# A change to a kernel

A Trainium2 kernel in Tile. Each change is traced through the code before it is run; then its result is given, and at the end why.

## The inputs

From the reference program:

~~~python
D_MODEL = 1024
BATCH = 1
SEQ = 512
DEPTH = 2
N_MIXERS = 2
D_PLE = 256
D_FF = 2816
RMS_EPS = 1e-6
SSD_EXPAND = 2
SSD_D_INNER = SSD_EXPAND * D_MODEL
SSD_HEAD_DIM = 64
SSD_HEADS = SSD_D_INNER // SSD_HEAD_DIM
SSD_GROUPS = 8
SSD_D_STATE = 128
SSD_CONV = 5
SSD_CHUNK = 128
SSD_BC = SSD_GROUPS * SSD_D_STATE
SSD_CONV_DIM = SSD_D_INNER + 4 * SSD_BC
SSD_IN_DIM = SSD_D_INNER + SSD_CONV_DIM + 2 * SSD_HEADS
GRID_W = 64
NA_HEAD_DIM = 64
NA_HEADS = D_MODEL // NA_HEAD_DIM
NA_WIN_ROWS = 8
NA_WIN_COLS = 16
NA_QBLOCK_COLS = 16
NA_KBLOCK_COLS = NA_QBLOCK_COLS + NA_WIN_COLS
NA_RPB_ROWS = 2 * NA_WIN_ROWS - 1
NA_RPB_COLS = 2 * NA_WIN_COLS - 1
N_SSD_LAYERS = (DEPTH + 1) // 2
N_NA_LAYERS = DEPTH // 2
kernel_name = "bidir_hybrid_ssd_natten_macaron"
~~~

The reference program's inputs, by name, type and shape:

~~~text
x: float32 [1, 512, 1024]
p: float32 [2, 1, 512, 256]
ffn1_norm: float32 [2, 1024]
ffn1_w_gu: float32 [2, 1024, 5632]
ffn1_w_down: float32 [2, 2816, 1024]
mix_norm: float32 [2, 1024]
ffn2_norm: float32 [2, 1024]
ffn2_w_gu: float32 [2, 1024, 5632]
ffn2_w_down: float32 [2, 2816, 1024]
ple_norm: float32 [2, 1024]
ple_w_gate: float32 [2, 1024, 1024]
ple_w_proj: float32 [2, 256, 1024]
ple_post_norm: float32 [2, 1024]
ssd_w_in: float32 [1, 1024, 8256]
ssd_conv_w: float32 [1, 5, 6144]
ssd_conv_b: float32 [1, 6144]
ssd_dt_bias: float32 [1, 2, 32]
ssd_a_log: float32 [1, 2, 32]
ssd_d: float32 [1, 32]
ssd_norm: float32 [1, 2048]
ssd_w_out: float32 [1, 2048, 1024]
na_w_qkv: float32 [1, 1024, 3072]
na_q_norm: float32 [1, 64]
na_k_norm: float32 [1, 64]
na_rpb: float32 [1, 16, 15, 31]
na_w_out: float32 [1, 1024, 1024]
~~~

## The kernel

This version passes the check below. Parts that the changes do not touch are left out, as marked.

~~~python
from contextlib import ExitStack
import concourse.bass as bass
import concourse.tile as tile
from concourse import mybir
from concourse._compat import with_exitstack
F32 = mybir.dt.float32
F32R = mybir.dt.float32r
I32 = mybir.dt.int32
AF = mybir.ActivationFunctionType
ALU = mybir.AluOpType
AX = mybir.AxisListType
P = 128
T = 512
D = 1024
KD = D // P
DEPTH = 2
FF = 2816
NF = FF // P
FIRST = ((0, 6), (6, 10), (10, 14), (14, 18), (18, 22))
OTHERS = ((0, 4), (4, 8), (8, 12), (12, 16), (16, 22))
HT = T // 2
EPS = 1e-6
NH = 32
NG = 8
NC = T // P
NEG = -1.0e30
SCRATCH = 1024
FILL = 12288 - 10016
C_G1, C_GM, C_G2, C_GP, C_GQ = 0, 16, 32, 48, 64
C_SN = 80
C_D = 96
C_CW = 112
C_CB = 352
C_DTB, C_NQ, C_NK = 400, 401, 402
C_N = 403
M_LE, M_GE, M_GT, M_LT, M_ID, M_BLK, M_SEL = 0, 128, 256, 384, 512, 640, 768
M_N = 896
KC0 = (0, 8, 24, 32)
VAR = (0, 1, 1, 2)
def ffn_order(chunks):
    for f in range(chunks[0][1]):
        yield "plain", f
    for c in range(1, len(chunks)):
        a, b = chunks[c]
        blocks = [(p, i) for p in range(a // 2, b // 2) for i in range(7)]
        d = 0
        for n, (p, i) in enumerate(blocks):
            yield "block", p, i
            while d < KD and (d + 1) * len(blocks) <= KD * (n + 1):
                yield "down", c - 1, d
                d += 1
    yield "between",
    for d in range(KD):
        yield "down", len(chunks) - 1, d
@with_exitstack
def trunk(ctx, tc, A, out):
    nc = tc.nc
    v, s, g, te, sy = nc.vector, nc.scalar, nc.gpsimd, nc.tensor, nc.sync
    cp = ctx.enter_context(tc.tile_pool(name="cp", bufs=1))
    sp = ctx.enter_context(tc.tile_pool(name="sp", bufs=12))
    fp = ctx.enter_context(tc.tile_pool(name="fp", bufs=1))
    v.memset(fp.tile([P, FILL // 4], F32, name="fill")[:, :1], 0.0)
    wp = ctx.enter_context(tc.tile_pool(name="wp", bufs=4))
    bp = ctx.enter_context(tc.tile_pool(name="bp", bufs=1))
    ps = ctx.enter_context(tc.tile_pool(name="ps", bufs=2, space=bass.MemoryType.PSUM))
    dp = ctx.enter_context(tc.tile_pool(name="dp", bufs=1, space=bass.MemoryType.DRAM))
    uid = [0]
    def nm(t):
        uid[0] += 1
        return f"{t}{uid[0]}"
    def sm(shape, dt=F32):
        return sp.tile([P] + list(shape), dt, name=nm("sm"), tag="sm", bufs=12)
    def slot(tag, bufs):
        return lambda dt=F32: bp.tile([P, T], dt, name=nm(tag), tag=tag, bufs=bufs)
    hs, t2, sc, sq = slot("hs", 8), slot("t2", 7), slot("sc", 15), slot("sq", 4)
    def md(dt=F32):
        return bp.tile([P, 2, T], dt, name=nm("md"), tag="md", bufs=24)
    def xa(dt=F32R):
        return md(dt)
    def rt():
        return bp.tile([P, T], F32, name=nm("rt"), tag="rt", bufs=3)
    def bank(tag, bufs):
        return ps.tile([P, T], F32, name=nm("ps"), tag=tag, bufs=bufs)
    mm_bank = lambda: bank("mm", 5)
    px_bank = lambda: bank("px", 3)
    cst = cp.tile([P, C_N], F32, name="cst")
    h = [hs() for _ in range(KD)]
    msk = cp.tile([P, M_N], F32, name="msk")
    ones_d = cp.tile([P, P], F32, name="ones_d")
    v.memset(ones_d, 1.0 / D)
    idle = ps.tile([P, T], F32, name="idle", tag="px", bufs=3)
    for _ in range(14):
        te.matmul(out=idle[:, :P], lhsT=ones_d, rhs=ones_d, start=True, stop=True)
    warm = cp.tile([P, 1], F32, name="warm")
    ident = msk[:, M_ID:M_ID + P]
    def col(i):
        return cst[:, i:i + 1]
    def park(k):
        hd = dp.tile([P, T], F32, name=nm("hd"))
        sy.dma_start(out=hd, in_=h[k])
        h[k] = None
        return hd
    def fetch(k, hd):
        h[k] = hs()
        sy.dma_start(out=h[k], in_=hd)
# ... lines 106 to 113 left out
                def ahead(p, i_):
                    if i_ == 0:
                        yield "g", [gw[p - plain // 2, x, y] for x, y in ((1, 0), (0, 0), (1, 1), (0, 1))]
                    yield "s", (p, i_)
# ... lines 118 to 149 left out
    loads = [x for what, a in todo if what in "gu"
             for x in (zip(a, ("wr", "wr", "md", "md")) if what == "g" else [(a, "wr")])]
    todo = iter(todo)
    raws, ready, splits, group, blocks = [], [], [], [], {}
    waiting = {"wr": 0, "md": 0}
    def load_unit():
        src, tag = loads.pop(0)
        raw = wp.tile([P, 1024], F32, name=nm("wr"), tag="wr", bufs=4) if tag == "wr" else wide()
        n = src.shape[-1]
        sy.dma_start(out=raw[:, :n], in_=src)
        raws.append((raw, n, tag))
        waiting[tag] += 1
    def take():
        if not raws:
            load_unit()
        raw, n, tag = raws.pop(0)
        waiting[tag] -= 1
        return raw, n
    def top_up():
        while loads and waiting[loads[0][1]] < {"wr": 3, "md": 2}[loads[0][1]]:
            load_unit()
    def split_raw(raw, n):
        hi = wp.tile([P, 1024], F32R, name=nm("wh"), tag="wh", bufs=3)
        splits.append(s.copy(out=hi[:, :n], in_=raw[:, :n]))
        lo = wp.tile([P, 1024], F32R, name=nm("wl"), tag="wl", bufs=3)
        v.tensor_sub(out=lo[:, :n], in0=raw[:, :n], in1=hi[:, :n])
        ready.append((hi, lo))
    def wide():
        return md().rearrange("p a b -> p (a b)")
    def prep_next():
        item = next(todo, None)
        if item is None:
            return False
        what, a = item
        if what == "u":
# ... lines 185 to 204 left out
        top_up()
        return True
    def unit(last=False):
        while (not last or not ready) and len(ready) < 3 and prep_next():
            pass
        return ready.pop(0)
    def ahead(norm):
        with tc.issue_after(norm.ss.last.ins):
            for _ in range(4):
                prep_next()
    def part(xp, x, cols):
        return xp[x][:, cols] if isinstance(xp, tuple) else xp[:, x, cols]
    def gemm(pt, w, pairs, first=True, last=True, off=0, cols=slice(0, T), behind=False):
        hi, lo = w
        n = len(pairs)
        for k, xp in enumerate(pairs):
            sl = slice((off + k) * P, (off + k + 1) * P)
            m = te.matmul(out=pt, lhsT=hi[:, sl], rhs=part(xp, 0, cols), start=first and k == 0, stop=False)
            if behind and k == 0:
                tc.keep_in_program_order(m)
            te.matmul(out=pt, lhsT=hi[:, sl], rhs=part(xp, 1, cols), start=False, stop=False)
            gemm.last = te.matmul(out=pt, lhsT=lo[:, sl], rhs=part(xp, 0, cols), start=False,
                                  stop=last and k == n - 1)
    def side_by_side(pts, pairs, mid=None, at=4):
        ws = [unit() for _ in pts]
        k = len(pairs) - 1
        for pt, w in zip(pts, ws):
# ... lines 232 to 237 left out
        for pt, w in zip(pts, ws):
            gemm(pt, w, pairs[k:], first=False, off=k)
        if mid and at > k:
            mid()
    def split(dst, src, gain):
        if gain is None:
            cast = s.copy(out=dst[:, 0, :], in_=src)
            v.tensor_sub(out=dst[:, 1, :], in0=src, in1=dst[:, 0, :])
        else:
            cast = s.activation(out=dst[:, 0, :], in_=src, func=AF.Copy, scale=gain)
            v.scalar_tensor_tensor(out=dst[:, 1, :], in0=src, scalar=gain, in1=dst[:, 0, :],
                                   op0=ALU.mult, op1=ALU.subtract)
        return cast
    def newton_rsqrt(m, y, a):
        v.tensor_scalar(out=y.bitcast(I32), in0=m.bitcast(I32), scalar1=1, scalar2=None, op0=ALU.arith_shift_right)
        v.tensor_scalar(out=y.bitcast(I32), in0=y.bitcast(I32), scalar1=-1, scalar2=0x5F3759DF,
                        op0=ALU.mult, op1=ALU.add)
        for _ in range(3):
            v.tensor_mul(out=a, in0=y, in1=y)
            v.scalar_tensor_tensor(out=a, in0=a, scalar=-0.5, in1=m, op0=ALU.mult, op1=ALU.mult)
            last = v.scalar_tensor_tensor(out=y, in0=a, scalar=1.5, in1=y, op0=ALU.add, op1=ALU.mult)
        return last
    class SumSq:
        def __init__(self):
            self.acc = None
        def add(self, src, fast=False):
            q = sq()
            s.activation(out=q, in_=src, func=AF.Square)
            if self.acc is None:
                self.acc = q
            else:
                (v if fast else g).tensor_add(out=self.acc, in0=self.acc, in1=q)
        def rsqrt(self, scale=1.0, eps=EPS):
            pt = px_bank()
            te.matmul(out=pt, lhsT=ones_d, rhs=self.acc, start=True, stop=True)
            m, a, y = sc(), sc(), rt()
            v.tensor_scalar(out=m, in0=pt, scalar1=scale, scalar2=eps, op0=ALU.mult, op1=ALU.add)
            newton_rsqrt(m, y, a)
            return y
        def begin(self, scale=1.0, eps=EPS):
            pt = px_bank()
            for c in range(NC):
                te.matmul(out=pt[:, c:c + 1], lhsT=self.acc[:, c * P:(c + 1) * P], rhs=ones_d[:, :1],
                          start=True, stop=True)
            m, a, self.y = sm([NC]), sm([NC]), sm([NC])
            v.tensor_scalar(out=m, in0=pt[:, :NC], scalar1=scale, scalar2=eps, op0=ALU.mult, op1=ALU.add)
            self.last = newton_rsqrt(m, self.y, a)
        def end(self):
            pt = px_bank()
            for c in range(NC):
                te.matmul(out=pt[:, c * P:(c + 1) * P], lhsT=self.y[:, c:c + 1].to_broadcast([P, P]), rhs=ident,
                          start=True, stop=True)
            r = rt()
            s.copy(out=r, in_=pt)
            return r
    class Norm:
        def __init__(self, gain, alloc=xa):
            self.gain = gain
            self.alloc = alloc
            self.ss = SumSq()
            self.pairs = []
        def prep(self, k, count=True):
            pr = self.alloc()
            self.last_cast = split(pr, h[k], col(self.gain + k))
            self.pairs.append(pr)
            if count:
                self.count(k)
        def count(self, k, fast=False):
            self.ss.add(h[k], fast=fast or k == KD - 1)
        def factor(self):
            return self.ss.rsqrt()
        def begin(self, half=False):
            if half:
                self.ss.begin(4.0, 4.0 * EPS)
            else:
                self.ss.begin()
        def end(self):
            return self.ss.end()
    def ffn(norm, nxt, between=None, first=None, at=4):
        R = [None]
        mids = {}
        held = []
        def mid():
            norm.begin()
            ahead(norm)
# ... lines 323 to 354 left out
        def activate(f, pg, pu):
            gm = t2()
            v.tensor_mul(out=gm, in0=pg, in1=R[0])
            s.activation(out=gm, in_=gm, func=AF.Silu)
            um = t2()
            v.tensor_mul(out=um, in0=pu, in1=R[0])
            v.tensor_mul(out=um, in0=um, in1=gm)
            m = md(F32R)
            split(m, um, None)
            mids[f] = m
        xs = [[None] * 4 for _ in range(7)]
        x11 = []
        def sc_r():
            return bp.tile([P, T], F32R, name=nm("sc"), tag="sc", bufs=15)
# ... lines 369 to 389 left out
            def room():
                if kk < 3:
                    return sc_r(), sc_r()
                m = md(F32R)
                return m[:, 0, :], m[:, 1, :]
# ... lines 395 to 418 left out
            def add(to, other):
                v.tensor_add(out=k[to], in0=pt, in1=k[other])
# ... lines 421 to 449 left out
        def halve(hl, x, c):
            x = x.rearrange("p (j t) -> p j t", j=2)
            s.copy(out=hl[0][:, :, c], in_=x)
            v.tensor_sub(out=hl[1][:, :, c], in0=x, in1=hl[0][:, :, c])
        made, left = None, [0, 1, 2, 3]
# ... lines 455 to 489 left out
        pp = []
# ... lines 491 to 502 left out
        def finish():
            r3 = ss.end()
            for n in range(KD):
                pp[n] = (pp[n], r3)
        yield pp, (lambda: ss.begin(4.0, 4.0 * EPS)), finish
    def ple(l, norm, pp, nxt):
        halves = (slice(0, T // 2), slice(T // 2, T))
        def gate(n, pt, R, cs):
            if isinstance(pp[n], tuple):
                p_, r3 = pp[n]
                tc.keep_in_program_order(
                    v.scalar_tensor_tensor(out=p_, in0=p_, scalar=col(C_GQ + 8 * l + n), in1=r3, op0=ALU.mult,
                                           op1=ALU.mult))
                pp[n] = p_
            u = t2()[:, cs]
            v.tensor_mul(out=u, in0=pt, in1=R[:, cs])
            s.activation(out=u, in_=u, func=AF.Tanh)
            v.scalar_tensor_tensor(out=u, in0=u, scalar=1.0, in1=pp[n][:, cs], op0=ALU.add, op1=ALU.mult)
            v.tensor_add(out=h[n][:, cs], in0=h[n][:, cs], in1=u)
        R = None
        for n in range(KD):
# ... lines 524 to 537 left out
            if n == 1:
                R = norm.end()
# ... lines 540 to 544 left out
    def ssd(norm, nxt):
        ccw = cp.tile([P, 288], F32, name="ccw")
        v.tensor_scalar(out=ccw, in0=cst[:, C_CW:C_CW + 288], scalar1=0.5, scalar2=None, op0=ALU.mult)
        ea = cp.tile([P, 64], F32, name="ea")
        sy.dma_start(out=ea, in_=A["alog"].to_broadcast([P, 64]))
        tc.keep_in_program_order(s.activation(out=ea, in_=ea, func=AF.Exp))
        ones_t = cp.tile([P, P], F32, name="ones_t")
        v.memset(ones_t, 1.0)
        hk = list(h)
        hd = [park(k) for k in range(KD)]
        ptd = mm_bank()
        gemm(ptd, unit(), norm.pairs)
        norm.begin()
        pt0, w0 = mm_bank(), unit()
        gemm(pt0, w0, norm.pairs[:5], last=False)
        R = norm.end()
        gemm(pt0, w0, norm.pairs[5:], first=False, off=5)
        keep = md()
        dtk = keep[:, 0, :].rearrange("p (c k) -> p c k", c=NC)
        cum = keep[:, 1, :256].rearrange("p (d c h) -> p d c h", d=2, c=NC)
        dte = keep[:, 1, 256:].rearrange("p (d c h) -> p d c h", d=2, c=NC)
        cdec = cp.tile([P, 3, 2, 32], F32, name="cdec")
        crow = dp.tile([2, NH, T], F32, name="crow")
        vrow = dp.tile([2, NH, T], F32, name="vrow")
# ... lines 569 to 572 left out
        for k in range(KD):
            t = t2()
            v.scalar_tensor_tensor(out=t, in0=hk[k], scalar=col(norm.gain + k), in1=R, op0=ALU.mult, op1=ALU.mult)
            xn.append(md(F32R))
            split(xn[k], t, None)
        def steps():
            c4 = lambda ap: ap.rearrange("p (c k) -> p c k", c=NC)
            pt = px_bank()
            for c in range(NC):
                te.transpose(out=pt[:, c * 64:(c + 1) * 64], in_=zf[:64, c * P:(c + 1) * P], identity=ident[:64, :64])
            z, e, q, acc = [sc()[:, :256] for _ in range(4)]
            s.copy(out=z, in_=pt[:, :256])
            v.scalar_tensor_tensor(out=e, in0=z, scalar=-1.0, in1=z, op0=ALU.mult, op1=ALU.max)
            s.activation(out=e, in_=e, func=AF.Exp, scale=-1.0)
            v.tensor_scalar(out=q, in0=e, scalar1=2.0, scalar2=None, op0=ALU.add)
            v.reciprocal(out=q, in_=q)
            g.tensor_mul(out=e, in0=e, in1=q)
            g.tensor_mul(out=q, in0=e, in1=e)
            v.tensor_scalar(out=acc, in0=q, scalar1=1.0 / 15, scalar2=None, op0=ALU.mult)
            for i in (13, 11, 9, 7, 5, 3):
                v.scalar_tensor_tensor(out=acc, in0=acc, scalar=1.0 / i, in1=q, op0=ALU.add, op1=ALU.mult)
            v.scalar_tensor_tensor(out=acc, in0=acc, scalar=1.0, in1=e, op0=ALU.add, op1=ALU.mult)
            v.tensor_scalar(out=z, in0=z, scalar1=0.0, scalar2=None, op0=ALU.max)
            v.scalar_tensor_tensor(out=dtk[:, :, :64], in0=c4(acc), scalar=2.0, in1=c4(z), op0=ALU.mult, op1=ALU.add)
            v.scalar_tensor_tensor(out=dtk[:, :, 64:], in0=dtk[:, :, :64], scalar=-1.0,
                                   in1=ea.unsqueeze(1).to_broadcast([P, NC, 64]), op0=ALU.mult, op1=ALU.mult)
            pc = px_bank()
            for i, (mk, o) in enumerate(((M_LE, 64), (M_GE, 96), (M_GT, 64), (M_LT, 96))):
                te.matmul(out=pc[:, i * P:(i + 1) * P], lhsT=msk[:, mk:mk + P], rhs=dtk[:, :, o:o + 32],
                          start=True, stop=True)
            s.copy(out=keep[:, 1, :256], in_=pc[:, :256])
            s.activation(out=keep[:, 1, 256:], in_=pc[:, 256:], func=AF.Exp)
            pz = px_bank()
            te.matmul(out=pz[:, :256], lhsT=ones_t, rhs=dtk[:, :, 64:128], start=True, stop=True)
            for st in range(3):
                for dr in range(2):
                    c = st if dr == 0 else 3 - st
                    s.activation(out=cdec[:, st, dr, :], in_=pz[:, c * 64 + dr * 32:c * 64 + dr * 32 + 32], func=AF.Exp)
            v.tensor_mul(out=dte, in0=dte, in1=dtk[:, :, :64].rearrange("p c (d h) -> p d c h", d=2))
            v.tensor_scalar(out=dtk[:, :, 64:], in0=dtk[:, :, :64], scalar1=1.0e-37, scalar2=None, op0=ALU.max)
            s.activation(out=dtk[:, :, 64:], in_=dtk[:, :, 64:], func=AF.Ln)
            pr = px_bank()
            rowt = sc()
            for dr in range(2):
                te.transpose(out=pr[:, dr * P:(dr + 1) * P], in_=keep[:, 1, dr * P:(dr + 1) * P], identity=ident)
            s.copy(out=rowt[:, :256], in_=pr[:, :256])
            s.activation(out=rowt[:, 256:], in_=pr[:, :256], func=AF.Exp)
            for dr in range(2):
                for c in range(NC):
                    sy.dma_start(out=crow[dr, :, c * P:(c + 1) * P], in_=rowt[c * 32:(c + 1) * 32, dr * P:(dr + 1) * P])
                    sy.dma_start(out=vrow[dr, :, c * P:(c + 1) * P],
                                 in_=rowt[c * 32:(c + 1) * 32, 256 + dr * P:256 + (dr + 1) * P])
        ydram = dp.tile([16, P, T], F32, name="ydram")
        ss = SumSq()
        def conv(src, ct, dst, raw):
            if raw:
                xb = t2()
                v.tensor_mul(out=xb, in0=src, in1=R)
                src = xb
            a = t2()
            w = lambda j: ccw[:, j * 48 + ct:j * 48 + ct + 1]
            s.activation(out=a, in_=src, func=AF.Identity, scale=w(2), bias=ccw[:, 240 + ct:241 + ct])
            for j in (0, 1, 3, 4):
                o = j - 2
                lo, hi = max(0, -o), T - max(0, o)
                v.scalar_tensor_tensor(out=a[:, lo:hi], in0=src[:, lo + o:hi + o], scalar=w(j), in1=a[:, lo:hi],
                                       op0=ALU.mult, op1=ALU.add)
            th = t2()
            s.activation(out=th, in_=a, func=AF.Tanh)
            v.scalar_tensor_tensor(out=dst, in0=th, scalar=1.0, in1=a, op0=ALU.add, op1=ALU.mult)
        def project(gi):
            bt, ct_, xt, zt = md(), md(), md(), md()
            cts = (16 + gi, 32 + gi, 24 + gi, 40 + gi, 2 * gi, 2 * gi + 1)
            dsts = (bt[:, 0], bt[:, 1], ct_[:, 0], ct_[:, 1], xt[:, 0], xt[:, 1])
            for i in range(8):
                raw = gi == 0 and i < 3
                if gi == 0 and i == 0:
                    pt = pt0
                else:
                    pt = mm_bank()
                    gemm(pt, unit(), norm.pairs if raw else xn)
                if gi > 1 and i == 0:
                    yield
                if i < 6:
                    conv(pt, cts[i], dsts[i], raw)
                else:
                    th = t2()
                    s.activation(out=th, in_=pt, func=AF.Tanh, scale=0.5)
                    v.scalar_tensor_tensor(out=zt[:, i - 6, :], in0=th, scalar=1.0, in1=pt, op0=ALU.add, op1=ALU.mult)
                yield bt, ct_, xt, zt
        def bc4(ap):
            return ap.unsqueeze(2).to_broadcast([P, 4, 64])
        def f4(ap):
            return ap.rearrange("p (a b) -> p a b", a=4)
        cs = lambda c: slice(c * P, (c + 1) * P)
        def expo(gi, j):
            hd, dr = 4 * gi + j // 2, j % 2
            cb = hs()
            sy.dma_start(out=cb, in_=crow[dr, hd:hd + 1, :].to_broadcast([P, T]))
            e = sc()
            for c in range(NC):
                s.activation(out=e[:, cs(c)], in_=cb[:, cs(c)], func=AF.Relu, scale=-1.0,
                             bias=cum[:, dr, c, hd:hd + 1])
            for c in range(NC):
                s.activation(out=e[:, cs(c)], in_=e[:, cs(c)], func=AF.Exp, scale=-1.0,
                             bias=dtk[:, c, 64 + dr * 32 + hd:65 + dr * 32 + hd])
            return e
        def scan(gi, bt, ct_, xt, zt, e0):
            h0 = 4 * gi
            es = [e0]
            def masked(j):
                g.tensor_mul(out=es[j], in0=es[j], in1=cbm[j % 2])
                if j % 2:
                    g.tensor_add(out=es[j - 1], in0=es[j - 1], in1=es[j])
            tok = []
            for c in range(NC):
                pt = px_bank() if c < 3 else mm_bank()
                for i, src in enumerate((xt[:, 0], xt[:, 1], bt[:, 0], bt[:, 1])):
                    te.transpose(out=pt[:, cs(i)], in_=src[:, cs(c)], identity=ident)
                if c % 2 == 0:
                    tk = md()
                copied[:] = [s.copy(out=tk[:, c % 2, :], in_=pt)]
                tok.append(tk[:, c % 2, :])
            if gi == NG - 1:
                yield
            cbm = []
            for dr in range(2):
                pt = px_bank()
                for c in range(NC):
                    te.matmul(out=pt[:, cs(c)], lhsT=bt[:, dr, cs(c)], rhs=ct_[:, dr, cs(c)], start=True, stop=True)
                m = sc()
                mk = (M_LE, M_GE)[dr]
                v.tensor_mul(out=m.rearrange("p (c q) -> p c q", c=NC), in0=pt.rearrange("p (c q) -> p c q", c=NC),
                             in1=msk[:, mk:mk + P].unsqueeze(1).to_broadcast([P, NC, P]))
                cbm.append(m)
            es.append(expo(gi, 1))
            yield
            xds = []
            for st in range(3):
                xd = sc()
                for dr in range(2):
                    c = st if dr == 0 else 3 - st
                    dl = slice(dr * 256, (dr + 1) * 256)
                    g.tensor_mul(out=f4(xd[:, dl]), in0=f4(tok[c][:, :256]), in1=bc4(dte[:, dr, c, h0:h0 + 4]))
                xds.append(xd)
            masked(0)
            masked(1)
            es.append(expo(gi, 2))
            masked(2)
            yield
            final = gi == NG - 1
            es.append(expo(gi, 3))
            masked(3)
            if final:
                es.append(expo(gi, 4))
                masked(4)
            yield
            prev = []
            for st in range(3):
                if st % 2 == 0:
                    pv = md()
                dst = pv[:, st % 2, :]
                xd = xds[st]
                pt = px_bank()
                for dr in range(2):
                    c = st if dr == 0 else 3 - st
                    dl = slice(dr * 256, (dr + 1) * 256)
                    te.matmul(out=pt[:, dl], lhsT=tok[c][:, 256 + dr * P:256 + (dr + 1) * P], rhs=xd[:, dl],
                              start=True, stop=True)
                if st == 0:
                    s.copy(out=dst, in_=pt)
                else:
                    for dr in range(2):
                        dl = slice(dr * 256, (dr + 1) * 256)
                        v.tensor_mul(out=f4(dst[:, dl]), in0=f4(prev[-1][:, dl]), in1=bc4(cdec[:, st, dr, h0:h0 + 4]))
                    v.tensor_add(out=dst, in0=dst, in1=pt)
                prev.append(dst)
            for j in (5, 6) if final else (4,):
                es.append(expo(gi, j))
                masked(j)
            yield
            def within(j):
                pd = px_bank()
                for c in range(NC):
                    for hh in range(2):
                        o = (2 * j + hh) * 64
                        te.matmul(out=pd[hh * 64:(hh + 1) * 64, cs(c)], lhsT=tok[c][:, o:o + 64],
                                  rhs=es[4 * j + 2 * hh][:, cs(c)], start=c == 0, stop=c == NC - 1)
                y = sc()
                v.scalar_tensor_tensor(out=y, in0=xt[:, j, :], scalar=col(C_D + 2 * gi + j), in1=pd,
                                       op0=ALU.mult, op1=ALU.add)
                return y
            def across(j):
                res = []
                for dr in range(2):
                    po = px_bank()
                    vb = hs()
                    for hh in range(2):
                        hd = h0 + 2 * j + hh
                        sy.dma_start(out=vb[hh * 64:(hh + 1) * 64, :],
                                     in_=vrow[dr, hd:hd + 1, :].to_broadcast([64, T]))
                    cc = (1, 2, 3) if dr == 0 else (0, 1, 2)
                    for c in cc:
                        st = c - 1 if dr == 0 else 2 - c
                        o = dr * 256 + j * P
                        te.matmul(out=po[:, cs(c)], lhsT=prev[st][:, o:o + P], rhs=ct_[:, dr, cs(c)],
                                  start=True, stop=True)
                    rg = slice(cc[0] * P, (cc[-1] + 1) * P)
                    v.tensor_mul(out=vb[:, rg], in0=po[:, rg], in1=vb[:, rg])
                    res.append((rg, vb))
                return res
            def gated(j, y, parts):
                for rg, vb in parts:
                    g.tensor_add(out=y[:, rg], in0=y[:, rg], in1=vb[:, rg])
                def finish():
                    v.tensor_mul(out=y, in0=y, in1=zt[:, j, :])
                    ss.add(y)
                    if gi == NG - 1:
                        late.append(y)
                    else:
                        sy.dma_start(out=ydram[2 * gi + j], in_=y)
                if gi == NG - 1:
                    finish()
                else:
                    pending.append(finish)
            y = within(0)
            for j in (7,) if final else (5,):
                es.append(expo(gi, j))
                masked(j)
            yield
            gated(0, y, across(0))
            if final:
                parts = across(1)
                yield
                gated(1, within(1), parts)
                yield
                return
            es.append(expo(gi, 6))
            masked(6)
            yield
            es.append(expo(gi, 7))
            masked(7)
            parts = across(1)
            yield
            gated(1, within(1), parts)
            yield
        late, pending = [], []
        rows = {}
        def row(k, pr):
            if k in rows:
                return rows.pop(k)
            yt = pr[:, 1, :].bitcast(F32)
            sy.dma_start(out=yt, in_=ydram[k])
            return yt
        def early_rows():
            for k in range(6):
                rows[k] = t2()
                sy.dma_start(out=rows[k], in_=ydram[k])
            for k in (6, 7):
                held_[k] = md(F32R)
                rows[k] = row(k, held_[k])
        held_, row_cast = {}, []
        copied = []
        def pairs_of(ks):
            res = []
            for k in ks:
                pr = held_.pop(k) if k in held_ else md(F32R)
                yt = row(k, pr) if k < 14 else late[k - 14]
                row_cast[:] = [split(pr, yt, col(C_SN + k))]
                res.append(pr)
            return res
        parts = []
        def out_half():
            two = [(mm_bank(), unit()) for _ in range(2)]
            for d in range(KD):
                if d < 2:
                    for k in range(4 * d, 4 * d + 4):
                        for pt, w in two:
                            gemm(pt, w, prs[k:k + 1], first=k == 0, last=k == 7, off=k)
                    done_ = [pt for pt, _ in two] if d else []
                else:
                    done_ = [mm_bank()]
                    gemm(done_[0], unit(), prs)
                for pt in done_:
                    if len(parts) % 2 == 0:
                        m = md()
                    s.copy(out=m[:, len(parts) % 2, :], in_=pt)
                    parts.append(m[:, len(parts) % 2, :])
                yield
        for i, cur in enumerate(project(0)):
            if i == 2:
                steps()
        e0 = expo(0, 0)
        for gi in range(NG):
            beside = project(gi + 1) if gi + 1 < NG else out_half()
            sn = scan(gi, *cur, e0)
            if gi == NG - 1:
                next(sn)
                prs = pairs_of(range(8))
            if gi:
                if gi < NG - 1:
                    next(beside)
                next(sn)
            for i, r in enumerate(beside):
                cur = r
                while pending:
                    with tc.issue_after((row_cast if gi == NG - 1 else copied)[0].ins):
                        pending.pop(0)()
                if i or gi == NG - 1:
                    next(sn, None)
                if i == 5 and gi == NG - 2:
                    early_rows()
                if i == 6 and gi + 1 < NG:
                    e0 = expo(gi + 1, 0)
            if not gi:
                next(sn)
        prs = pairs_of(range(8, 16))
        ss.begin(0.5, 4.0 * EPS)
        for d in range(KD):
            pt, w = mm_bank(), unit(d == KD - 1)
            gemm(pt, w, prs[:4], last=False)
            if d == 0:
                r2 = ss.end()
            old = sc()
            sy.dma_start(out=old, in_=hd[d])
            gemm(pt, w, prs[4:], first=False, off=4)
            h[d] = hs()
            u = t2()
            grid = "p (r c) -> p r c"
            by_column = h[d].rearrange("p (c r) -> p r c", c=64)
            if d < KD - 1:
                v.tensor_add(out=u, in0=pt, in1=parts[d])
                v.tensor_mul(out=u, in0=u, in1=r2)
                v.tensor_add(out=by_column, in0=old.rearrange(grid, c=64), in1=u.rearrange(grid, c=64))
            else:
                v.tensor_mul(out=u, in0=parts[d], in1=r2)
                v.tensor_add(out=by_column, in0=old.rearrange(grid, c=64), in1=u.rearrange(grid, c=64))
                w = t2()
# ... lines 911 to 914 left out
    def attention(norm, nxt):
        hd = [park(k) for k in range(KD)]
        gqk = cp.tile([P, 1], F32, name="gqk")
        v.scalar_tensor_tensor(out=gqk, in0=col(C_NQ), scalar=0.125, in1=col(C_NK), op0=ALU.mult, op1=ALU.mult)
        kz = []
        R = None
        sel_ = sc(F32R)
        sel = sel_[:, :P]
        s.copy(out=sel, in_=msk[:, M_SEL:M_SEL + P])
        def keys(js):
            nonlocal R
            raw, sq_, wait = [], [], []
            for j in js:
                if j == 7:
                    yield
                if j == 0:
                    pts = [mm_bank(), mm_bank()]
                    side_by_side(pts, norm.pairs, norm.begin, 7)
                    wait += enumerate(pts)
                if j < 2:
                    continue
                pt = mm_bank()
                if j == 2:
                    w = unit()
                    gemm(pt, w, norm.pairs[:4], last=False)
                    R = norm.end()
                    gemm(pt, w, norm.pairs[4:], first=False, off=4)
                else:
                    gemm(pt, unit(), norm.pairs)
                if j == 4:
                    yield
                wait.append((j, pt))
                while wait:
                    i, p = wait.pop(0)
                    if i % 2 == 0:
                        kt = md()
                    kj = kt[:, i % 2, :]
                    v.tensor_mul(out=kj, in0=p, in1=R)
                    q, qh, ql = t2(), sc(F32R), sc(F32R)
                    s.activation(out=q, in_=kj, func=AF.Square)
                    s.copy(out=qh, in_=q)
                    g.tensor_sub(out=ql, in0=q, in1=qh)
                    sq_ += [(i, qh), (i, ql)]
                    raw.append(kj)
            yield
            kst = px_bank()
            with tc.issue_after(gemm.last.ins):
                for n, (j, q) in enumerate(sq_):
                    o = 16 * j + 2 * js[0]
                    te.matmul(out=kst[:8], lhsT=sel[:, o:o + 8], rhs=q, start=n == 0, stop=n == 7)
                m, rk, ra = sc(), sc(), sc()
                v.tensor_scalar(out=m[:8], in0=kst[:8], scalar1=EPS, scalar2=None, op0=ALU.add)
            yield
            newton_rsqrt(m[:8], rk[:8], ra[:8])
            rkd = dp.tile([8, T], F32, name=nm("rkd"))
            sy.dma_start(out=rkd, in_=rk[:8])
            yield
            for i in range(4):
                rb = sc()
                for a in range(2):
                    r_ = slice(a * 64, (a + 1) * 64)
                    sy.dma_start(out=rb[r_], in_=rkd[2 * i + a:2 * i + a + 1, :].to_broadcast([64, T]))
                v.scalar_tensor_tensor(out=rb, in0=raw[i], scalar=gqk, in1=rb, op0=ALU.mult, op1=ALU.mult)
                kn = md(F32R)
                split(kn, rb, None)
                kd = dp.tile([P, 2, T], F32, name=nm("kd"))
                sy.dma_start(out=kd, in_=kn.bitcast(F32))
                kz.append(kd)
                if js[0]:
                    yield
            yield
        made = {}
        def half_gemm(pt, w, half):
            gemm(pt, w, norm.pairs[4 * half:4 * half + 4], first=half == 0, last=half == 1, off=4 * half)
        def project(j):
            bt, bu = md().rearrange("p x (y k) -> p (x y) k", y=2), sq().rearrange("p (x k) -> p x k", x=2)
            sy.dma_start(out=bt, in_=A["bias"][j, :, :4, :])
            sy.dma_start(out=bu, in_=A["bias"][j, :, 4:, :])
            bias = [[(bt[:, n] if n < 4 else bu[:, n - 4]) for n in range(3 * a, 3 * a + 3)] for a in range(2)]
            pt, w = mm_bank(), unit()
            half_gemm(pt, w, 0)
            yield
            half_gemm(pt, w, 1)
            qb = t2()
            v.tensor_mul(out=qb, in0=pt, in1=R)
            qq = sc()
            s.activation(out=qq, in_=qb, func=AF.Square)
            qs = [bp.tile([P, T], F32R, name=nm("hs"), tag="hs", bufs=8) for _ in range(2)]
            s.copy(out=qs[0], in_=qb)
            v.tensor_sub(out=qs[1], in0=qb, in1=qs[0])
            qk = []
            for a in range(2):
                r_ = slice(a * 64, (a + 1) * 64)
                qt = bp.tile([P, T], F32R, name=nm("hs"), tag="hs", bufs=8)
                kt = md(F32R)
                for x in range(2):
                    c_ = slice(x * 64, (x + 1) * 64)
                    sy.dma_start(out=qt[c_].bitcast(F32), in_=qs[x][r_].bitcast(F32))
                    sy.dma_start(out=kt[c_].bitcast(F32), in_=kz[j][r_])
                qk.append((qt, kt))
            yield
            pt, w = mm_bank(), unit()
            half_gemm(pt, w, 0)
            pq = px_bank()
            for b in range(4):
                te.matmul(out=pq[:, 2 * b:2 * b + 2], lhsT=qq[:, b * P:(b + 1) * P], rhs=msk[:, M_BLK:M_BLK + P:64],
                          start=True, stop=True)
            mq, rq = sm([8]), sm([8])
            v.tensor_scalar(out=mq, in0=pq[:, :8], scalar1=EPS, scalar2=None, op0=ALU.add)
            newton_rsqrt(mq, rq, sm([8]))
            yield
            half_gemm(pt, w, 1)
            vt = t2()
            v.tensor_mul(out=vt, in0=pt, in1=R)
            made[j] = (bias, qk, rq, vt)
            yield
        opr = [None] * 8
        def attend(j):
            bias, qk, rq, vt = made.pop(j)
            st, pT = {}, {}
            def scores(bs):
                pscore = [px_bank() for _ in range(2)]
                for n, b in enumerate(bs):
                    for (qt, kt), p in zip(qk, pscore):
                        for y in range(2):
                            te.matmul(out=p[:, n * 256:(n + 1) * 256], lhsT=qt[:, b * P:(b + 1) * P],
                                      rhs=kt[:, y, KC0[b] * 8:KC0[b] * 8 + 256], start=y == 0 and n == 0,
                                      stop=y == 1 and n == 1)
                for n, b in enumerate(bs):
                    soften(b, [p[:, n * 256:(n + 1) * 256] for p in pscore])
            def soften(b, pscore):
                x = st[b] = sc()
                for a in range(2):
                    sl = slice(a * 256, (a + 1) * 256)
# ... lines 1049 to 1053 left out
                for a in range(2):
                    sl = slice(a * 256, (a + 1) * 256)
                    s.activation(out=x[:, sl], in_=x[:, sl], func=AF.Exp, bias=mx[:, a:a + 1],
                                 accum_out=su[:, a:a + 1])
                v.reciprocal(out=su, in_=su)
                for a in range(2):
                    sl = slice(a * 256, (a + 1) * 256)
                    if a:
                        v.tensor_scalar(out=x[:, sl], in0=x[:, sl], scalar1=su[:, a:a + 1], scalar2=None, op0=ALU.mult)
                    else:
                        s.activation(out=x[:, sl], in_=x[:, sl], func=AF.Copy, scale=su[:, a:a + 1])
            vk_ = md()
            def values(half):
                pv = px_bank()
                for i in range(4):
                    b, u = 2 * half + i // 2, i % 2
                    k0 = KC0[b] * 8 + u * P
                    te.transpose(out=pv[:, i * P:(i + 1) * P], in_=vt[:, k0:k0 + P], identity=ident)
                s.copy(out=vk_[:, half, :], in_=pv)
            vk = vk_.rearrange("p x (i d) -> p (x i) d", d=P)
            def turn(b):
                pp = px_bank()
                x = st.pop(b)
                for i in range(4):
                    te.transpose(out=pp[:, i * P:(i + 1) * P], in_=x[:, i * P:(i + 1) * P], identity=ident)
                y = pT[b] = sc()
                s.copy(out=y, in_=pp)
            def weigh(po):
                for b in range(3, -1, -1):
                    y = pT.pop(b)
                    for u in range(2):
                        for a in range(2):
                            i = 2 * a + u
                            te.matmul(out=po[a * 64:(a + 1) * 64, b * P:(b + 1) * P],
                                      lhsT=vk[:, 2 * b + u, a * 64:(a + 1) * 64], rhs=y[:, i * P:(i + 1) * P],
                                      start=b == 3 and u == 0, stop=b == 0 and u == 1)
            for x in range(2):
                scores((2 * x, 2 * x + 1))
                values(x)
                yield
            for x in range(2):
                turn(2 * x)
                turn(2 * x + 1)
                yield
            po = mm_bank()
            weigh(po)
            op = opr[j] = md(F32R)
            split(op, po, None)
            yield
        outs = []
        def out_start():
            for d in range(4):
                pt, w = mm_bank(), unit()
                gemm(pt, w, opr[:3], last=False)
                yield
                gemm(pt, w, opr[3:6], first=False, last=False, off=3)
                outs.append((pt, w))
                yield
        near, far = keys(range(4)), keys(range(4, 8))
        next(near)
        next(far)
        next(near)
        next(near)
        next(far)
        next(near)
        next(far)
        live = []
        for j in range(9):
            beside = project(j) if j < 8 else out_start()
            for n, _ in enumerate(beside):
                if (j, n) == (0, 1) or n == 1 and 0 < j < 6:
                    next(far)
                for x in list(live):
                    if next(x, 0) == 0:
                        live.remove(x)
            if j < 8:
                live.append(attend(j))
        for x in live:
            list(x)
        for d in range(KD):
            if d < 4:
                pt, w = outs[d]
                gemm(pt, w, opr[6:], first=False, off=6)
            else:
                pt = mm_bank()
                gemm(pt, unit(d == KD - 1), opr)
            fetch(d, hd[d])
            v.tensor_add(out=h[d], in0=pt, in1=h[d])
# ... lines 1142 to 1145 left out
    begun = [(loads.pop(0)[0], wp.tile([P, 1024], F32, name=nm("wr"), tag="wr", bufs=4)) +
             tuple(md(F32R).rearrange("p a b -> p (a b)") for _ in range(2)) for _ in range(4)]
    s.dma_start(out=cst[:, :C_GM], in_=A["cst"][:, :C_GM])
    s.activation(out=warm, in_=ones_d[:, 0:1], func=AF.Silu)
    for _ in begun:
        next(todo)
    def half(x):
        return slice(512 * x, 512 * x + 512)
    def bring(u, x):
        sy.dma_start(out=begun[u][1][:, half(x)], in_=begun[u][0][:, half(x)])
    def cut(u, x):
        src, raw, hi, lo = begun[u]
        cast = s.copy(out=hi[:, half(x)], in_=raw[:, half(x)])
        v.tensor_sub(out=lo[:, half(x)], in0=raw[:, half(x)], in1=hi[:, half(x)])
        return cast
    order = (0, (0, 0), (1, 0), 1, (2, 0), (3, 0), 2, 3, (0, 1), (1, 1), 4, 5, (2, 1), (3, 1), 6, 7)
# ... lines 1162 to 1169 left out
    for o in order:
        if isinstance(o, int):
            n.prep(o, False)
        else:
            last_cut = cut(*o)
    def first(pts, pairs):
        done_ = [0] * 4
        here, cut_ = 0, [0] * 4
        for o in order:
            if isinstance(o, int):
                here = o + 1
            else:
                cut_[o[0]] += 1
            for u in range(4):
                while done_[u] < min(here, 4 * cut_[u]):
                    k = done_[u]
                    gemm(pts[u], begun[u][2:], pairs[k:k + 1], first=k == 0, last=k == KD - 1, off=k)
                    done_[u] += 1
        prep_next()
        with tc.issue_after(splits[-1].ins):
            for k in range(KD):
                n.count(k, True)
        while len(ready) < 3:
            prep_next()
    for i in range(stop):
        l, w = divmod(i, 4)
        last = i == stop - 1
        m = None if last else Norm(gains[i + 1], (lambda: md(F32R)) if w == 2 else xa)
        nxt = done if last else m.prep
        if w == 0:
            ffn(n, nxt, first=first if i == 0 else None, at=8)
        elif w == 1:
            (ssd if l % 2 == 0 else attention)(n, nxt)
        elif w == 2:
            pp = ffn(n, nxt, ple_proj(l))
        else:
            ple(l, n, pp, nxt)
        n = m
def prepare(inp):
    import numpy as np
    def units(w):
        k, n = w.shape[0] // P, w.shape[1] // P
        return w.reshape(k, P, n, P).transpose(2, 1, 0, 3).reshape(n, P, k * P)
# ... lines 1213 to 1232 left out
    order = [64]
    for gi in range(NG):
        order += [32 + gi, 48 + gi, 40 + gi, 56 + gi, 16 + 2 * gi, 17 + 2 * gi, 2 * gi, 2 * gi + 1]
    o["w_in"] = wi[order]
# ... lines 1237 to 1283 left out
def kernel(**inputs):
# ... lines 1285 to 1289 left out
    A = {k[3:-5]: nc.dram_tensor(k, a.shape, mybir.dt.from_np(a.dtype), kind="ExternalInput").ap()
         for k, a in arrays.items()}
    out = nc.dram_tensor("out_0_dram", (P, KD, T), F32, kind="ExternalOutput").ap()
# ... lines 1293 to 1298 left out
~~~

## The check

Each version is built for the chip and then run in the instruction-level simulator with its race detector on. The run must end, and the outputs must be finite and agree with the reference within bounds. A version can fail by a data race, a semaphore race, a deadlock, NaN or inf, wrong values, a read of memory that it has not written, or a refusal by the build. The simulator fills memory that was never written with NaN and refuses most reads of bytes that still belong to an earlier tile. Tile gives a tile its slot at its first write; tiles of one tag take their slots in the order in which the code first writes them, while other ready work may be reordered; a deadlock over slots is found when the kernel is built.

## Change 1, to the kernel above

~~~diff
--- before.py
+++ after.py
@@ -25,7 +25,7 @@
 NC = T // P
 NEG = -1.0e30
 SCRATCH = 1024
-FILL = 12288 - 10016
+FILL = 12288 - 10016 - 0
 C_G1, C_GM, C_G2, C_GP, C_GQ = 0, 16, 32, 48, 64
 C_SN = 80
 C_D = 96
@@ -74,7 +74,7 @@
         return lambda dt=F32: bp.tile([P, T], dt, name=nm(tag), tag=tag, bufs=bufs)
     hs, t2, sc, sq = slot("hs", 8), slot("t2", 7), slot("sc", 15), slot("sq", 4)
     def md(dt=F32):
-        return bp.tile([P, 2, T], dt, name=nm("md"), tag="md", bufs=24)
+        return bp.tile([P, 2, T], dt, name=nm("md"), tag="md", bufs=26)
     def xa(dt=F32R):
         return md(dt)
     def rt():
@@ -686,12 +686,14 @@
                     g.tensor_add(out=es[j - 1], in0=es[j - 1], in1=es[j])
             tok = []
             for c in range(NC):
-                pt = px_bank() if c < 3 else mm_bank()
-                for i, src in enumerate((xt[:, 0], xt[:, 1], bt[:, 0], bt[:, 1])):
+                pt = px_bank() if c % 2 == 0 else mm_bank()
+                srcs = [xt[:, 0], xt[:, 1]] + [bt[:, dr] for dr in range(2) if c != 3 - 3 * dr]
+                w_ = P * len(srcs)
+                for i, src in enumerate(srcs):
                     te.transpose(out=pt[:, cs(i)], in_=src[:, cs(c)], identity=ident)
                 if c % 2 == 0:
                     tk = md()
-                copied[:] = [s.copy(out=tk[:, c % 2, :], in_=pt)]
+                copied[:] = [s.copy(out=tk[:, c % 2, :w_], in_=pt[:, :w_])]
                 tok.append(tk[:, c % 2, :])
             if gi == NG - 1:
                 yield
@@ -737,7 +739,7 @@
                 for dr in range(2):
                     c = st if dr == 0 else 3 - st
                     dl = slice(dr * 256, (dr + 1) * 256)
-                    te.matmul(out=pt[:, dl], lhsT=tok[c][:, 256 + dr * P:256 + (dr + 1) * P], rhs=xd[:, dl],
+                    te.matmul(out=pt[:, dl], lhsT=tok[c][:, 256 + P * (st and dr):384 + P * (st and dr)], rhs=xd[:, dl],
                               start=True, stop=True)
                 if st == 0:
                     s.copy(out=dst, in_=pt)
@@ -795,18 +797,21 @@
                     finish()
                 else:
                     pending.append(finish)
-            y = within(0)
-            for j in (7,) if final else (5,):
-                es.append(expo(gi, j))
-                masked(j)
-            yield
-            gated(0, y, across(0))
             if final:
+                y = within(0)
+                es.append(expo(gi, 7))
+                masked(7)
+                yield
+                gated(0, y, across(0))
                 parts = across(1)
                 yield
                 gated(1, within(1), parts)
                 yield
                 return
+            es.append(expo(gi, 5))
+            masked(5)
+            yield
+            here = across(0)
             es.append(expo(gi, 6))
             masked(6)
             yield
@@ -814,7 +819,9 @@
             masked(7)
             parts = across(1)
             yield
-            gated(1, within(1), parts)
+            ys = [within(j) for j in range(2)]
+            gated(0, ys[0], here)
+            gated(1, ys[1], parts)
             yield
         late, pending = [], []
         rows = {}
@@ -863,29 +870,31 @@
             if i == 2:
                 steps()
         e0 = expo(0, 0)
+        before = None
         for gi in range(NG):
             beside = project(gi + 1) if gi + 1 < NG else out_half()
             sn = scan(gi, *cur, e0)
             if gi == NG - 1:
+                next(before)
                 next(sn)
                 prs = pairs_of(range(8))
             if gi:
                 if gi < NG - 1:
                     next(beside)
+                    next(before)
                 next(sn)
             for i, r in enumerate(beside):
                 cur = r
                 while pending:
                     with tc.issue_after((row_cast if gi == NG - 1 else copied)[0].ins):
                         pending.pop(0)()
-                if i or gi == NG - 1:
+                if gi == NG - 1 or i and (i < 7 or not gi):
                     next(sn, None)
                 if i == 5 and gi == NG - 2:
                     early_rows()
                 if i == 6 and gi + 1 < NG:
                     e0 = expo(gi + 1, 0)
-            if not gi:
-                next(sn)
+            before = sn
         prs = pairs_of(range(8, 16))
         ss.begin(0.5, 4.0 * EPS)
         for d in range(KD):
@@ -1072,7 +1081,7 @@
                 s.copy(out=vk_[:, half, :], in_=pv)
             vk = vk_.rearrange("p x (i d) -> p (x i) d", d=P)
             def turn(b):
-                pp = px_bank()
+                pp = (px_bank, mm_bank)[b % 2]()
                 x = st.pop(b)
                 for i in range(4):
                     te.transpose(out=pp[:, i * P:(i + 1) * P], in_=x[:, i * P:(i + 1) * P], identity=ident)
@@ -1089,12 +1098,15 @@
                                       start=b == 3 and u == 0, stop=b == 0 and u == 1)
             for x in range(2):
                 scores((2 * x, 2 * x + 1))
-                values(x)
                 yield
+            values(0)
+            yield
+            values(1)
             for x in range(2):
                 turn(2 * x)
                 turn(2 * x + 1)
                 yield
+            yield
             po = mm_bank()
             weigh(po)
             op = opr[j] = md(F32R)
~~~

### Trace

1. The hunks in order.
- `FILL` gains `- 0`. The value stays 12288 - 10016 = 2272.
- Tag `md` goes from 24 to 26 slots of [P, 2, 512] fp32.
- `scan`: the `tok` transposes take px, mm, px, mm. Chunks 0 and 3 copy 384 columns instead of 512.
- State matmul: its `lhsT` column becomes 256 or 384, by `st and dr`.
- Scan tail: for gi < 7, `within(0)` moves to the last segment, where `within(1)` already stands, behind `across(0)` and `across(1)`.
- Driver: `before` carries the previous scan, and the `next(sn)` condition changes.
- `turn`: odd b takes an mm bank.
- `attend`: `values` gets its own segments and one empty yield is added.

2. `FILL`. The memset writes `[:, :1]` of a tile of FILL // 4 = 568 floats, 2272 bytes, in pool `fp`. Nothing is given back here.

3. `md`. Does the growth fit? One tile is 2 * 512 * 4 = 4096 bytes per partition, so the tag grows by 8192 bytes, from 98304 to 106496. All SBUF pools are entered on `ctx` in `trunk` and stay open together. In bytes per partition after the change:
- bp: hs 8 * 2048 = 16384; t2 7 * 2048 = 14336; sc 15 * 2048 = 30720; sq 4 * 2048 = 8192; rt 3 * 2048 = 6144; md 106496. Sum 182272.
- wp: wr 4 * 4096 = 16384; wh 3 * 4096 = 12288; wl 12288. Sum 40960.
- cp, unpadded: cst 1612, msk 3584, ones_d 512, warm 4, ccw 1152, ea 256, ones_t 512, cdec 768, gqk 4. Sum 8404.
- sp: the tag holds at least [8] fp32, 32 bytes, times 12 = 384.
- fp: 2272.
The total is 182272 + 40960 + 8404 + 384 + 2272 = 234292. Padding the small tiles to 32 bytes makes cp 8480 and the total 234368.

4. What is the limit? The Trainium skill's SBUF page gives 224 KiB active per partition on trn2, which is 229376 bytes, with the address space above it unbacked. It also names a 16 KiB descriptor scratch, which would leave about 208 KiB. The old total is 234368 - 8192 = 226176, which is above that, yet that version builds. The constant `SCRATCH = 1024` resolves the disagreement if the reserve is cut to 1 KiB: 229376 - 1024 = 228352, and 226176 fits with 2176 to spare. The new total passes 228352 by 6016. With no reserve at all it still passes 229376 by 4992.

5. Can any summand vanish? Dropping fp entirely leaves 232096, still 2720 too much. Dropping `ccw`, `ea`, `ones_t`, `cdec` and `gqk` as well, 2720 padded bytes, only reaches the bare physical size with no reserve, and nothing in the code closes `cp`. Tiles in left-out lines can only add. The tags `hs`, `sc`, `t2`, `sq`, `md`, `wr`, `wh` and `wl` are all in use. The overflow follows from the printed lines.

6. `tok`. Is an unwritten column read? The filter `c != 3 - 3 * dr` drops dr 0 at c = 3 and dr 1 at c = 0. So c = 0 holds bt[:, 0] at 256, c = 1 and 2 hold bt[:, 0] at 256 and bt[:, 1] at 384, and c = 3 holds bt[:, 1] at 256. For dr 0, chunks 0, 1, 2 read 256. For dr 1, st = 0 reads chunk 3 at 256, st = 1 chunk 2 at 384, st = 2 chunk 1 at 384. All match. The copy reads `pt[:, :w_]`, just what was transposed, and `within` reads only columns 0 to 255.

7. Driver counts. A scan with gi < 7 has seven yields up to `parts = across(1)`, then the `within` segment. At gi = 0 the loop steps at i = 1..7, seven times. At gi = 1 there is one `next(sn)` before the loop and i = 1..6 in it, again seven. Then `next(before)` runs the last segment exactly once, at gi = 7 as well. The extra `yield` in `project` for gi > 1 is met by `next(beside)`, and for project(1), driven from gi = 0, neither occurs. Each generator keeps its own `zt`, `tok` and `es`.

8. `pending`. Are finishes lost, or rows read early? Group 6's finishes are queued by `next(before)` at gi = 7 and popped on the first trip of `out_half`. They write `ydram[12]` and `ydram[13]`, read only by `pairs_of(range(8, 16))` afterwards. `early_rows` reads rows 0 to 7, from groups 0 to 3, popped well before. `row_cast` is filled by `pairs_of(range(8))` before the pop.

9. Slots in the longer scan. The two results of `across(0)` hold two `hs` tiles longer and `across(1)` adds two, so four of 8, leaving room for `cb`. In `sc`, es[0], es[2], es[4], es[6], the last odd e, two `cbm` and the next e0 make eight, and two `y` make ten of 15. For `md` near `early_rows`: xn 8, keep 1, two groups 8, tok 2, prev 2, held 2 make 23 of 26. No cycle shows.

10. `attend`. It now has seven segments against four yields per `project`. attend(5) gets eight steps during projects 6 and 7, so opr[3:6] is ready for `out_start`. attend(7) gets all seven within the eight trips of `out_start`. Do mm banks run out? At trip 6, `out_start` holds four banks and `po` takes the fifth. The odd `turn` calls come at trips 3 and 4, with two and three kept, and are emptied by `s.copy(out=y, in_=pp)`. PSUM stays within 5 mm plus 3 px banks. `vt` is written at the end of `project` and now lives to `values(1)`, two such tiles at most against 7 t2 slots.

11. Weighing. The reindexed `tok` reads, the scan carry-over and the attention reshuffle close on the printed lines. The `md` growth does not: 234368 bytes are asked for in partitions of 229376. This holds on every schedule and is met when the pools are laid out, before any instruction is simulated. The forecast is a refusal by the build for lack of SBUF space. The remaining doubt is how the builder counts its limit.

Verdict before the run: the build refuses it (chance of passing: 5 in 100).

### Result

The version was refused by the build.

~~~text
ValueError: Not enough space for pool "bp" with 178 kb per partition, max_allocated=0 in MemoryType.SB. There was 171.96875 kb per partition left
  Pool allocated at kernel.py:64
  line 1306, in kernel: trunk(tc, A, out)
~~~

## Trying a fix

Steps 3 to 5 found this: the 182272 bytes of `bp` are the message's 178 kb, against 171.96875 kb left. `bufs=26` for tag `md` set it off. At 4 kb per slot, 25 slots still need 174 kb; 24 need 170 kb and fit, without shrinking another tag.

~~~diff
--- before.py
+++ after.py
@@ -75,5 +75,5 @@
     hs, t2, sc, sq = slot("hs", 8), slot("t2", 7), slot("sc", 15), slot("sq", 4)
     def md(dt=F32):
-        return bp.tile([P, 2, T], dt, name=nm("md"), tag="md", bufs=26)
+        return bp.tile([P, 2, T], dt, name=nm("md"), tag="md", bufs=24)
     def xa(dt=F32R):
         return md(dt)
~~~

`bp` fits with 1.96875 kb over. The risk is a slot deadlock now that scans and `attend` live longer. Counting tiles with a later use, `md` reaches about 22 at `early_rows`, where `bt` of group 6 is finished, and about 21 in attention when `keys` is interleaved with `project(5)`. Both stay within 24. The other tags and the driver's step counts close on the printed lines; left-out lines keep some doubt. Chance of passing: 85 in 100.

The patched version deadlocked.

~~~text
DeadlockException: Deadlock detected!
Tile wh3287_18550 (needed by I-18551, InstTensorCopy from kernel.py::173) is waiting for a slot of tag 'wh' of pool 'wp' (bufs=3); all of that tag's slots are held by wh3212_18209, wh3245_18343, wh3262_18442.
Tile wr3301_18625 (needed by I-18626, InstDMACopy from kernel.py::159) is waiting for a slot of tag 'wr' of pool 'wp' (bufs=4); all of that tag's slots are held by wr3214_18213, wr3247_18347, wr3264_18446, wr3289_18554.
If the tiles on a line above must be live at the same time, raise bufs= for their tag or give some of them another tag.
  line 1305, in kernel: with tile.TileContext(nc) as tc:
~~~

### A second try, on top of the first

The first cause and patch were right: `bp` now fits, and a deadlock that the refusal hid shows. In `out_start`, `outs` keeps the weights of d = 0, 1, 2, all three `wh` slots, until the last loop reads `opr[6:]`. `unit()` prepares two calls ahead, so by the numbering wh3287 belongs to d = 3, whose bank is first written only with it. The change's empty `yield` after the turns put `po = mm_bank()` of `attend(7)` on trip 6, behind that bank. So d = 3 waits for `wh`, `wh` for `opr[7]`, `opr[7]` for `po`, and `po` for d = 3 in tag `mm`. Waiting `wr` follows from raws not yet split. `po` has to come by trip 5. Removing the empty `yield` does that; more `wh` slots of 4 kb would not fit.

~~~diff
--- before.py
+++ after.py
@@ -1107,5 +1107,4 @@
                 turn(2 * x + 1)
                 yield
-            yield
             po = mm_bank()
             weigh(po)
~~~

`attend(7)` now weighs on trip 5, when d = 0, 1, 2 hold three `mm` banks and `po` takes a fourth; d = 3 takes the fifth on trip 6. `opr[7]` no longer depends on wh3287, so the last loop can release the weights. `attend(5)` still ends during `project(7)`, before `opr[3:6]` is read, and tiles of `sc`, `md` and `vk_` close one trip sooner. A further fault in left-out lines or in the race check could still show. Chance of passing: 88 in 100.

The patched version passed the check.

The pass confirms that 24 `md` slots fit and that one trip less in `attend` ends the deadlock that the build found; the patched version was run in the simulator, not on a chip. The patch cures both faults. It gives up the two added `md` slots and the empty `yield`, and keeps the trip that the change gave to `values(0)` alone. Matching wh3287 to d = 3 rested partly on left-out lines 185 to 204 and 1049 to 1053.

## Why change 1 failed

Two rules decide the case. The first comes from the message: a pool must fit in the bytes left per partition. The passing version kept it with 24 `md` slots, which leave 2016 bytes; `- 0` in `FILL` frees nothing.

The second is that of slots: a tile waits until a slot of its tag is released, and tiles of one tag are first written in the order of the code. A tile must therefore not stand behind one whose first write needs, through any chain of reads and waits for slots, its own result. In `out_start` each weight kept in `outs` is released only after `gemm(pt, w, opr[6:], first=False, off=6)`, and so after `attend(7)`.

Before the change `attend` had five segments, so `po` of `attend(7)` came on trip 4, ahead of the bank of d = 3. The trip added for `values(0)` moves it to trip 5, still ahead. The empty `yield` moved it to trip 6, where `beside` is stepped first.

On a chip. The build refuses this version, so no program exists and nothing reaches a chip.

The trace in hindsight. The forecast was right for the build: steps 3 to 5 found the size of `bp`, and steps 3 and 5 hold.

Step 4's limit rested on a guess about `SCRATCH = 1024`. It gave an excess of 6016 bytes, where the message gives 182272 - 176096 = 6176. No run shows what the 160 bytes between them are.

Step 1 says that `values` gets its own segments. Only `values(0)` does; `values(1)` runs in the segment of the first two `turn` calls.

Step 10 fell short. It fitted `attend(7)` into eight trips and counted five `mm` banks, but did not follow the three `wh` slots that `outs` keeps, nor the order of `po` and the last bank. A count of banks that fits does not exclude a cycle through another tag. Step 11's statement that the attention reshuffle closes on the printed lines was therefore wrong, as the first try's deadlock shows. The same gap was left in the first try's forecast, which counted `md` in attention and took the other tags as closed.

The patched version keeps the code that steps 6 to 9 examined, apart from the size of `md`, and its pass agrees with their conclusions. No run tested those hunks alone.

To carry over. When a change raises the `bufs` of a large tag in a nearly full SBUF, multiply the added slots by the tile's bytes per partition and compare with the bytes the passing version has spare; here 8192 bytes met 2016. When a change moves a tile's first write later, follow what every tile ahead of it in its tag waits for, through the other tags as well.
